# A change to a kernel

A Trainium2 kernel in raw Bass for eight cores. Each change is traced through the code before it is run; then its result is given, and at the end why.

## The inputs

From the reference program:

~~~python
D_MODEL = 1024
BATCH = 1
SEQ = 1024
DEPTH = 1
CHUNK = 64
LEFT_CHUNKS = 8
BAND = (LEFT_CHUNKS + 1) * CHUNK
REL_CLIP = 128
REL_TABLE = CHUNK + REL_CLIP
RWKV_HEAD_DIM = 64
RWKV_WIDTH = D_MODEL
RWKV_HEADS = RWKV_WIDTH // RWKV_HEAD_DIM
DECAY_LORA = 64
ICLR_LORA = 64
GATE_LORA = 160
RWKV_IN = 3 * RWKV_WIDTH + DECAY_LORA + ICLR_LORA + GATE_LORA
ATT_HEAD_DIM = 64
ATT_WIDTH = D_MODEL
ATT_HEADS = ATT_WIDTH // ATT_HEAD_DIM
IN_WIDTH = RWKV_IN + 3 * ATT_WIDTH + 2 * D_MODEL
MEM_TOKENS = 256
MEM_HEADS = 4
MEM_WIDTH = D_MODEL // 2
MEM_HEAD_DIM = MEM_WIDTH // MEM_HEADS
FFN_HIDDEN = ((8 * D_MODEL) // 3 + 255) // 256 * 256
NORM_EPS = 1e-6
GROUP_NORM_EPS = 64e-5
MASK_VALUE = -1e30
kernel_name = "hybrid_rwkv7_chunkattn_gated_block"
_drawn_inputs = setup_inputs
def setup_inputs(seed: int = 0) -> dict:
    key = jax.random.key(seed)
    ks = iter(jax.random.split(key, 48))
    def nrm(shape, scale):
        return jax.random.normal(next(ks), shape, jnp.float32) * scale
    def gain(width=D_MODEL):
        return 1.0 + nrm((DEPTH, width), 0.02)
    L = DEPTH
    return {
        "x": nrm((BATCH, SEQ, D_MODEL), 1.0),
        "mem": nrm((BATCH, MEM_TOKENS, D_MODEL), 1.0),
        "g_pre_mix": gain(),
        "g_post_mix": gain(),
        "w_in": nrm((L, D_MODEL, IN_WIDTH), D_MODEL ** -0.5),
        "shift_mix": jax.random.uniform(next(ks), (L, RWKV_IN), jnp.float32),
        "decay_base": jax.random.uniform(next(ks), (L, RWKV_WIDTH), jnp.float32, -6.0, -1.0),
        "decay_up": nrm((L, DECAY_LORA, RWKV_WIDTH), DECAY_LORA ** -0.5),
        "iclr_base": nrm((L, RWKV_WIDTH), 0.5),
        "iclr_up": nrm((L, ICLR_LORA, RWKV_WIDTH), ICLR_LORA ** -0.5),
        "gate_up": nrm((L, GATE_LORA, RWKV_WIDTH), GATE_LORA ** -0.5),
        "key_norm_scale": 0.85 + nrm((L, RWKV_WIDTH), 0.02),
        "key_iclr_scale": 1.0 + nrm((L, RWKV_WIDTH), 0.02),
        "bonus_scale": nrm((L, RWKV_HEADS, RWKV_HEAD_DIM), 0.1),
        "lnx_w": gain(RWKV_WIDTH),
        "lnx_b": nrm((L, RWKV_WIDTH), 0.02),
        "rel_bias": nrm((L, ATT_HEADS, REL_TABLE), 0.1),
        "w_branch_a": nrm((L, RWKV_WIDTH, D_MODEL), RWKV_WIDTH ** -0.5),
        "w_branch_b": nrm((L, ATT_WIDTH, D_MODEL), ATT_WIDTH ** -0.5),
        "w_out": nrm((L, D_MODEL, D_MODEL), D_MODEL ** -0.5),
        "g_pre_cross": gain(),
        "g_post_cross": gain(),
        "g_mem": gain(),
        "w_q_mem": nrm((L, D_MODEL, MEM_WIDTH), D_MODEL ** -0.5),
        "w_kv_mem": nrm((L, D_MODEL, 2 * MEM_WIDTH), D_MODEL ** -0.5),
        "w_o_mem": nrm((L, MEM_WIDTH, D_MODEL), MEM_WIDTH ** -0.5),
        "g_pre_ffn": gain(),
        "g_post_ffn": gain(),
        "w_ffn_in": nrm((L, D_MODEL, 2 * FFN_HIDDEN), D_MODEL ** -0.5),
        "w_ffn_out": nrm((L, FFN_HIDDEN, D_MODEL), FFN_HIDDEN ** -0.5),
    }
def setup_inputs(seed=0):
    import zlib
    import numpy as np
    out = dict(_drawn_inputs(seed))
    spreads = {}
    factors = {'g_post_mix': 3.771,
     'key_norm_scale': 3.572,
     'key_iclr_scale': 3.351,
     'lnx_w': 3.913,
     'lnx_b': 3.724,
     'rel_bias': 5.006,
     'g_pre_cross': 4.537,
     'g_post_cross': 12.656,
     'g_mem': 2.949,
     'g_pre_ffn': 3.923,
     'g_post_ffn': 26.455}
    for name, (base, spread) in spreads.items():
        noise = np.random.default_rng([zlib.crc32(name.encode()), seed]).standard_normal(out[name].shape)
        drawn = base * np.exp(spread * noise) if base else spread * noise
        out[name] = __import__('jax').numpy.asarray(drawn.astype(out[name].dtype))
    for name, factor in factors.items():
        out[name] = (out[name] * factor).astype(out[name].dtype)
    return out
~~~

## The kernel

This version passes the check below. Parts that the changes do not touch are left out, as marked.

~~~python
from contextlib import ExitStack
import numpy as np
import concourse.bass as bass
from concourse import mybir
F32 = mybir.dt.float32
F32R = mybir.dt.float32r
ALU = mybir.AluOpType
ACT = mybir.ActivationFunctionType
AX = mybir.AxisListType
P = 128
CORES = 8
D = 1024
SEQ = 1024
KT = D // P
NT = SEQ // P
HALF = 512
PAIRS = D // P
C = 64
NC = SEQ // C
OWN = SEQ - P
N = 64
# ... lines 22 to 25 left out
BAND = BANDT * P
# ... lines 27 to 30 left out
MEM = 256
MH = 4
FFN = 2816
FFT = FFN // P
FN = 352
EXP_HALF = 0.6065306597126334
EPS = 1e-6
GN_EPS = 64e-5
# ... lines 39 to 52 left out
Q_PRE = PAIRS * PP
# ... lines 54 to 59 left out
BLOCK_ORDER = [(name, i) for i in range(PAIRS) for name in PAIR_BLOCKS]
# ... lines 61 to 66 left out
RAWS, SPLITS = 2, 2
SQRT_SET, SIGMOID_SET, EXP_SET, SILU_SET = "sqrt_and_others", "sigmoid_and_others", "natural_log_exp_and_others", "silu_and_others"
# ... lines 69 to 89 left out
PLACES = {f"seq{n}": ["0"] for n in range(1, 15)}
# ... lines 91 to 107 left out
    scan, after = 1 <= i <= PAIRS, i >= 2
# ... lines 109 to 132 left out
    def sb(self, name, shape, dt=F32, ctx=None):
        return (ctx or self.ctx).enter_context(self.nc.sbuf_tensor(name, shape, dt))
    def sem(self, *names):
        found = [self.ctx.enter_context(self.nc.semaphore(n)) for n in names]
        return found if len(found) > 1 else found[0]
# ... lines 138 to 143 left out
        e.ident = e.consts[:, C_ID:C_ID + P]
# ... lines 145 to 148 left out
        e.sgate = e.sb("sig_gate", [P, 2, P])
        e.yb = e.sb("att_out", [P, PAIRS, P])
        e.sg = e.sb("gates", [P, 2, D])
        e.mem_k, e.mem_v = (e.sb(n, [P, SEQ]) for n in ("mem_k", "mem_v"))
        e.psum = ctx.enter_context(nc.psum_tensor("banks", [P, 8 * HALF], F32))
        e.ps = [e.psum[:, b * HALF:(b + 1) * HALF] for b in range(8)]
# ... lines 155 to 174 left out
        junk = e.sb("squares", [P, D], ctx=ctx)
        st = e.sb("stats", [P, 2, NT], ctx=ctx)
        ext = e.sb("ext", [2 * PAIRS, EXT], ctx=ctx)
        x_in = [e.sem(f"x_in{i}") for i in range(NT)]
        par_in, rel_in, squared, ms_made, sd_made, rs_made, x_normed, transposed, hi_made, lo_made, ext_made = e.sem(
            "par_in", "rel_in", "squared", "ms_made", "sd_made", "rs_made", "x_normed", "transposed", "hi_made", "lo_made", "ext_made")
        bank = lambda kt: e.ps[kt % 8]
        cols = lambda g: slice(g * HALF, (g + 1) * HALF)
# ... lines 183 to 268 left out
    done = sum(n for at, n in LEVELS_AT.items() if at < slot)
    return range(done, done + LEVELS_AT.get(slot, 0))
def mix_phase(e, mix):
    nc, d = e.nc, e.d
    sb = lambda name, shape, dt=F32: e.sb(name, shape, dt, mix)
# ... lines 274 to 296 left out
    st = sb("state", [P, 2, N])
    kT, vT, mask = (sb(n, [P, BAND]) for n in ("att_k", "att_v", "att_mask"))
    pr, bias = (sb(n, [P, 2, BAND]) for n in ("probs", "bias"))
    Bm = pr[:].rearrange("p j c -> p (j c)")[:, 0:SEQ].rearrange("p (t m) -> p t m", m=P)
    wide = lambda t: (t if isinstance(t, bass.AP) else t[:]).rearrange("p n k -> p (n k)")
    pT = [wide(T)[:, 0:BAND], wide(FA)[:, 0:BAND]]
    vtm = sb("att_v_tok", [P, BANDT, P])
    qT = sb("att_q", [P, P])
    top, less_top, sums, parts = (sb(n, [P, 2]) for n in ("att_max", "att_less_max", "att_sums", "att_parts"))
# ... lines 306 to 310 left out
    each = lambda ap, n: ap.rearrange("p (c t) -> p c t", t=1).broadcast_to([P, ap.shape[1], n])
# ... lines 312 to 345 left out
        for place in PLACES[name]:
            eng.wait_ge(filled[place], counts[place, name, i])
    def taken_out(eng, name, i):
        for place in PLACES[name]:
            eng.wait_ge(emptied[place], counts[place, name, i])
    def product_done(eng, name, i):
        place = PLACES[name][-1]
# ... lines 353 to 418 left out
        tt = nc.gpsimd.tensor_tensor
# ... lines 420 to 476 left out
    def _(pe):
        mm, tr = nc.tensor.matmul, nc.tensor.transpose
# ... lines 479 to 496 left out
        def step(name, i):
# ... lines 498 to 593 left out
            elif name in ("TV", "TB", "TQ", "TK"):
                src = {"TB": bt, "TK": kt_, "TQ": kq, "TV": vz}[name]
# ... lines 596 to 707 left out
    def _(act):
        go = nc.scalar.activation
# ... lines 710 to 726 left out
        def last_pair(name, i):
            part = int(name[-1]) if name[-1].isdigit() else 0
# ... lines 729 to 746 left out
        def scan(name, i):
            place = PLACES[name][0]
            filled_with(act, name, i)
            if name == "A":
                for q in range(BLK):
                    part = slice(q * B32, (q + 1) * B32)
# ... lines 753 to 769 left out
        def next_pair(name, i):
# ... lines 771 to 784 left out
            elif name in ("up0", "up1"):
                part = int(name[2])
# ... lines 787 to 847 left out
        def memory(name, i):
            part = int(name[-1]) if name[-1].isdigit() else 0
# ... lines 850 to 913 left out
    def _(vec):
        tt, ts, stt = nc.vector.tensor_tensor, nc.vector.tensor_scalar, nc.vector.scalar_tensor_tensor
        def shift(dst, mix_, name, i):
            src = two_of(name)
# ... lines 918 to 931 left out
        def last_pair(name, i):
            if name == "sc":
                vec.wait_ge(bias_masked, i)
                filled_with(vec, name, i)
                for j, place in ((0, U_), (1, "0")):
                    b = BANKS_OF[place][0]
                    nc.vector.tensor_tensor_reduce(out=pr[:, j], in0=e.psum[:, b * HALF:b * HALF + BAND], in1=bias[:, j], scale=1.0, scalar=-3e38, op0=ALU.add, op1=ALU.max,
                                                   accum_out=top[:, j:j + 1]).then_inc(emptied[place], 1)
# ... lines 940 to 968 left out
        def memory(name, i):
            part = int(name[-1]) if name[-1].isdigit() else 0
# ... lines 971 to 985 left out
        def levels(i, slot):
# ... lines 987 to 989 left out
            for s in cleared_at(slot):
                below, pairs = B32 - 1 - s, s // 2 + 1
                W = W_lane[:, 0:below * pairs].rearrange("p (i c) -> p i c", c=pairs)
                row = T_lane[:, s:s + 1, 0:pairs].broadcast_to([P, below, pairs])
# ... lines 994 to 997 left out
        def scan(name, i):
# ... lines 999 to 1007 left out
            elif name == "B":
                filled_with(vec, name, i)
                tt(Bs[:], by_chunk(two_of(name)), many(const(C_LOW, C), NB), ALU.mult).then_inc(emptied[T_], 1)
            elif name == "own":
                filled_with(vec, name, i)
                upto = const(C_UPEQ, C).rearrange("p (j a t) -> p j a t", j=1, a=1).broadcast_to([P, 2, 2, C])
                src = two_of(name).rearrange("p (j a t) -> p j a t", j=2, t=C)[:, :, 0:2]
                tt(own[:], src, upto, ALU.mult).then_inc(emptied[X_], 1)
# ... lines 1016 to 1026 left out
            elif name == "X32":
                filled_with(vec, name, i)
                ts(X32[:], by_chunk(two_of(name))[:, :, 0:B32], -1.0, None, ALU.mult).then_inc(emptied[T_], 1)
            elif name == "KE":
                filled_with(vec, name, i)
                taken_out(vec, "TK", i)
                tt(by_head(Km), by_head(Km), two_of(name).rearrange("p (j c k) -> p j c k", j=2, k=N), ALU.subtract).then_inc(emptied[X_], 1)
            elif name == "ownK":
                filled_with(vec, name, i)
                tt(Kr[:], own[:, :, 1], by_bank(two_of(name))[:, :, 0:C], ALU.subtract).then_inc(emptied[U_], 1)
            elif name == "ownQ":
                filled_with(vec, name, i)
                tt(Gr[:], by_bank(rt[:, (i - 1) % 2]), by_bank(two_of(name))[:, :, 0:C], ALU.subtract).then_inc(emptied[T_], 1)
            elif name == "QE":
                filled_with(vec, name, i)
                tt(GT[:].rearrange("p h c k -> p (h c) k"), many(const(C_EYE, N), NB), by_chunk(two_of(name)), ALU.subtract).then_inc(emptied[U_], 1)
            elif name == "H":
                filled_with(vec, name, i)
                scale = lam[:, (i - 1) % 3].rearrange("p (c h k) -> p h c k", h=2, k=1).broadcast_to([P, 2, NT, N])
                tt(H[:], two_of(name).rearrange("p (h c k) -> p h c k", h=2, k=N), scale, ALU.mult).then_inc(emptied[X_], 1)
        ts(om[:], e.par[:], -1.0, 1.0, ALU.mult, ALU.add).then_inc(om_made, 1)
# ... lines 1048 to 1076 left out
                if 1 <= i <= PAIRS:
                    levels(i, slot)
                for name in states[1:]:
                    state(name, i)
UNITS = [("wa", 8), ("wo", 8), ("cq", 4), ("co", 4)]
# ... lines 1082 to 1091 stand in the diff
    after = {}
    for k, u in enumerate(SPLIT_UNITS):
        if k >= SPLIT_RING:
            used = max([SPLIT_UNITS[k - SPLIT_RING]] + [w for w in WHOLE_UNITS if w <= u - RING])
            after.setdefault(used, []).append(k)
    return after
# ... lines 1098 to 1105 stand in the diff
        sb = lambda name, shape, dt=F32: e.sb(f"tail_{name}", shape, dt, ctx)
        ring = sb("w_ring", [P, RING, 2 * HALF])
# ... lines 1108 to 1137 stand in the diff
        width_of = lambda u: 2 * (FN if FFN_UNITS[0] <= u < FFN_UNITS[1] else HALF)
        def low_made(eng, k):
            eng.wait_ge(w_lo, k + 1)
        @block.sync
        def _(sp):
            def unit(u):
                if u >= RING:
                    if u - RING in WHOLE_UNITS:
                        sp.wait_ge(u_done, u - RING + 1)
                    else:
                        low_made(sp, SPLIT_UNITS.index(u - RING))
                f0, f1 = FFN_UNITS
                if f0 <= u < f1:
                    sp.dma_start(ring[:, u % RING, 0:2 * FN], d["ffn_units"][u - f0]).then_inc(u_in[u % RING], 16)
                else:
# ... lines 1153 to 1161 stand in the diff
            def unit(u, banks, lhs, width, kts, first, last_kt):
                to = e.ps[banks][:, 0:width]
                if u in WHOLE_UNITS:
                    pe.wait_ge(u_in[u % RING], 16 * (u // RING + 1))
                    for n, kt in enumerate(kts):
                        last = mm(to, lhs(kt), ring[:, u % RING, n * width:(n + 1) * width], start=kt == first, stop=kt == last_kt)
                else:
                    k = SPLIT_UNITS.index(u)
                    low_made(pe, k)
                    for n, kt in enumerate(kts):
                        hi, lo = lhs(kt)
                        w_high, w_low = (w[:, k % SPLIT_RING, n * width:(n + 1) * width] for w in (whi, wlo))
                        mm(to, hi, w_high, start=kt == first, stop=False)
# ... lines 1175 to 1186 stand in the diff
                        pe.wait_ge(ready, before + steps * (k // 4 + 1))
# ... lines 1188 to 1230 stand in the diff
                    pe.wait_ge(hidT_lo, n - 1)
                for k, t in enumerate(new_tiles(n)):
                    last = tr(e.ps[4 + n % 2][:, k * P:(k + 1) * P], hid[:, t * P:(t + 1) * P], e.ident)
                last.then_inc(hidT_mm, 1)
            for n in range(FFN // FN):
                if n >= 2:
                    pe.wait_ge(hid_made, n - 1)
# ... lines 1238 to 1252 stand in the diff
            def load_rows(rows, done):
                for n in rows:
                    act.dma_start(rowg[:, n % ROW_PLACES], bass.AP(tensor=d["g_rows"].tensor, offset=n * D, ap=[[0, P], [1, D]])).then_inc(done, 16)
            def split(k):
                u = SPLIT_UNITS[k]
                act.wait_ge(u_in[u % RING], 16 * (u // RING + 1))
# ... lines 1259 to 1343 stand in the diff
            def split(k):
                u = SPLIT_UNITS[k]
# ... lines 1346 to 1378 stand in the diff
            ts(gst[:, 0], gst[:, 0], -1.0 / N, None, ALU.mult).then_inc(gn, 1)
            gn_done("mean")
            tt(heads(y[:]), heads(y[:]), each(gst[:, 0], N), ALU.add).then_inc(gn, 1)
            gn_done("center")
# ... lines 1383 to 1442 stand in the diff
                vec.wait_ge(hidT_copied, n + 1)
# ... lines 1444 to 1466 stand in the diff
def units_of(w, width=HALF):
# ... lines 1468 to 1473 stand in the diff
    c[:, C_ID:C_ID + P] = r == t
    c[:, C_LOW:C_LOW + C] = t[:, :C] < r % C
    c[:, C_UPEQ:C_UPEQ + C] = r % C <= t[:, :C]
    c[:, C_EYE:C_EYE + N] = r % N == np.arange(N)[None, :]
# ... lines 1478 to 1481 left out
def inverse_start():
    row, pair = np.arange(B32)[:, None], np.arange(B32 // 2)[None, :]
    lanes = [row == 2 * pair + lane % B32 // NB for lane in range(P)]
    return np.stack(lanes).reshape(P, B32 * B32 // 2).astype(np.float32)
def attention_mask(core):
    row, col = np.arange(P)[:, None], np.arange(BAND)[None, :]
    seen = (col >= row // CH * CH) & (col < LEFT + (row // CH + 1) * CH) & (core * P + P - BAND + col >= 0)
    return np.where(seen, 0.0, MASKED).astype(np.float32)
def lay_out(i):
    a = {k: v[0] for k, v in i.items()}
    win = a["w_in"]
    cols = lambda s, n: win[:, s:s + n]
    base = 3 * D + 288
    r, k, v = (blocks_of(cols(n * D, D)) for n in range(3))
    aq, ak, av = (blocks_of(cols(base + n * D, D)) for n in range(3))
    lora = np.zeros((D, LORA_BLOCKS * P), win.dtype)
    lora[:, 0:288] = cols(3 * D, 288)
    by_name = {"k": k, "r": r, "v": v, "ak": ak, "av": av, "aq": aq}
# ... lines 1500 to 1506 stand in the diff
    gate_up[0], gate_up[1, :32] = a["gate_up"][:P], a["gate_up"][P:]
    lora_up = np.concatenate([a["decay_up"], a["iclr_up"]]).reshape(P, PAIRS, P).transpose(1, 0, 2)
    sm = a["shift_mix"]
    rows = np.stack([sm[0:D], sm[D:2 * D], sm[2 * D:3 * D], a["decay_base"], a["iclr_base"], a["key_norm_scale"], a["key_iclr_scale"], a["bonus_scale"].reshape(-1)])
# ... lines 1511 to 1538 left out
~~~

## The check

Each version is built for the chip and then run in the instruction-level simulator with its race detector on. The run must end, and the outputs must be finite and agree with the reference within bounds. A version can fail by a data race, a semaphore race, a deadlock, NaN or inf, wrong values, a read of memory that it has not written, or a refusal by the build. The simulator fills memory that was never written with NaN and refuses most reads of bytes that still belong to an earlier tile.

## Change 1, to the kernel above

~~~diff
--- before.py
+++ after.py
@@ -1082,10 +1082,11 @@
 UNITS += [(f"f{n}{s}", 4) for n in range(FFN // FN) for s in "gu"] + [("fd", FFT)]
 FIRST = {name: sum(k for _, k in UNITS[:n]) for n, (name, _) in enumerate(UNITS)}
 LAST = {name: FIRST[name] + k for name, k in UNITS}
+MIDDLE = {name: FIRST[name] + k // 2 for name, k in UNITS}
 N_UNITS = sum(k for _, k in UNITS)
 FFN_UNITS = (FIRST["f0g"], FIRST["fd"])
 RING, SPLIT_RING = 9, 4
-WHOLE = ("co",)
+WHOLE = ("cq", "co")
 SPLIT_UNITS = [u for name, k in UNITS if name not in WHOLE for u in range(FIRST[name], FIRST[name] + k)]
 WHOLE_UNITS = [u for name, k in UNITS if name in WHOLE for u in range(FIRST[name], FIRST[name] + k)]
 def splits_after():
@@ -1098,8 +1099,9 @@
 SPLITS_AFTER = splits_after()
 (ROW_LNW, ROW_LNB, ROW_POST_MIX, ROW_PRE_CROSS, ROW_POST_CROSS, ROW_PRE_FFN, ROW_POST_FFN) = range(7)
 GAIN_ROWS, ROW_PLACES = 7, 5
-NORM_ROWS = [n % ROW_PLACES for n in (ROW_POST_MIX, ROW_PRE_CROSS, ROW_POST_CROSS, ROW_PRE_FFN, ROW_POST_FFN)]
-GN_STEPS = ["sum", "mean", "center", "square", "var", "ms", "rs", "scale", "gain", "add"]
+GN_STEPS = ["sum", "mean", "center", "square", "var", "scale", "gain", "add"]
+(NORM_POST_MIX, NORM_PRE_CROSS, NORM_POST_CROSS, NORM_PRE_FFN, NORM_POST_FFN) = range(5)
+EARLY_DOWN = 4
 def tail_phase(e):
     nc, d = e.nc, e.d
     with ExitStack() as ctx:
@@ -1108,30 +1110,39 @@
         whi, wlo = (sb(n, [P, SPLIT_RING, 2 * HALF], F32R) for n in ("w_high", "w_low"))
         rowg = sb("gain_rows", [P, ROW_PLACES, D])
         x, tmp, mixed = (sb(n, [P, D]) for n in ("x_own", "scaled_rows", "merged"))
-        junk = tmp
+        both_gains, x_gained = sb("both_gains", [P, D]), sb("x_gained", [P, D])
         sg = e.sg
-        ahi, alo = (sb(n, [P, 2, KT, P], F32R) for n in ("act_high", "act_low"))
+        ahi, alo = (sb(n, [P, KT, P], F32R) for n in ("act_high", "act_low"))
+        hT = sb("cross_in_T", [P, KT, P])
         km, vm = e.mem_k[:].rearrange("p (h t) -> p h t", h=MH), e.mem_v[:].rearrange("p (t n) -> p t n", t=2)
-        q, qT, oT = sb("cross_q", [P, MH * P]), sb("cross_q_T", [P, MH, P]), sb("cross_out", [P, MH, P])
-        pr, pT = sb("cross_probs", [P, MH, MEM]), sb("cross_probs_T", [P, MH * 2, P])
+        qT, oT = sb("cross_q_T", [P, MH, P]), sb("cross_out", [P, MH, P])
+        pr, pT = sb("cross_probs", [P, MH, MEM]), sb("cross_probs_T", [P, MH, 2 * P])
         hid = sb("ffn_hidden", [P, FFN])
         gup = hid[:, 0:2 * D].rearrange("p (t d) -> p t d", t=2)
         hid_hi, hid_lo = (sb(n, [P, FFT, P], F32R) for n in ("ffn_hidden_high", "ffn_hidden_low"))
-        st, gst, sm = sb("stats", [P, 16]), sb("group_stats", [P, 4, 2 * PAIRS]), sb("cross_small", [P, 4, MH])
+        st, gst, sm = sb("norm_stats", [P, 5, 5]), sb("group_stats", [P, 4, 2 * PAIRS]), sb("cross_small", [P, 4, MH])
+        eps = sb("eps", [P, 2])
         u_in = [e.sem(f"u_in{s}") for s in range(RING)]
         w_hi, w_lo, bonus_made, y_gated, scaled_b = e.sem("u_high", "u_low", "bonus_made", "y_gated", "scaled_b")
         yT_lo, mT_lo, hT_lo, hidT_lo = e.sem("yT_low", "mT_low", "hT_low", "hidT_low")
         u_done, rows_in, rows_in2, rows_in3, gup_in, x_in, out_done = e.sem("u_done", "rows_in", "rows2_in", "rows3_in", "gup_in", "x_own_in", "out_done")
-        n_sq, n_ms, n_root, n_rs, n_scaled, x_made, xn_made = e.sem("n_sq", "n_ms", "n_root", "n_rs", "n_scaled", "residual_made", "xn_made")
-        gn, gn_root, gate_mm = e.sem("gn", "gn_root", "gate_mm")
+        eps_set, n_sq, x_made, hx_made, gains_made = e.sem("eps_set", "n_sq", "residual_made", "hx_made", "gains_made")
+        gained_rows, gained_u, out_made, final_gained = e.sem("gained_rows", "gained_u", "out_made", "final_gained")
+        gn, gn_ln, gn_root, gate_mm = e.sem("gn", "gn_ln", "gn_root", "gate_mm")
         yT_mm, yT_copied, merged, mT_mm, mT_copied, hT_mm, hT_copied = e.sem("yT_mm", "yT_copied", "merges", "mT_mm", "mT_copied", "hT_mm", "hT_copied")
-        q_copied, qT_mm, qT_copied, s_mm, s_max, s_exp, s_norm, pT_mm, pT_copied, o_mm, o_copied = e.sem(
-            "q_copied", "qT_mm", "qT_copied", "s_mm", "s_max", "s_exp", "s_norm", "pT_mm", "pT_copied", "o_mm", "o_copied")
+        cT_mm, q_mm, qT_copied, s_mm, s_max, s_exp, s_norm, pT_mm, pT_copied, o_mm, o_copied, s_sums = e.sem(
+            "cT_mm", "q_mm", "qT_copied", "s_mm", "s_max", "s_exp", "s_norm", "pT_mm", "pT_copied", "o_mm", "o_copied", "s_sums")
+        cT_copied = e.sem("cT_copied0", "cT_copied1")
         silu, hid_made, hidT_mm, hidT_copied = e.sem("silu_made", "hid_made", "hidT_mm", "hidT_copied")
         span = lambda b, n: e.psum[:, b * HALF:b * HALF + n]
         wide = lambda t: (t if isinstance(t, bass.AP) else t[:]).rearrange("p k t -> p (k t)")
         heads = lambda ap: ap.rearrange("p (h n) -> p h n", n=N)
         each = lambda ap, n: ap.rearrange("p (c t) -> p c t", t=1).broadcast_to([P, ap.shape[1], n])
+        half = lambda h: slice(h * HALF, (h + 1) * HALF)
+        gain_row = lambda n: rowg[:, n % ROW_PLACES]
+        s_bank, q_bank, pT_bank = (6, 7, 3, 2), (4, 5, 4, 5), (0, 1, 4, 5)
+        stat = lambda n, what: st[:, n, what:what + 1]
+        (SUM0, SUM1, BIAS, LOG, RS) = range(5)
         tiles_after = [(n + 1) * FN // P for n in range(FFN // FN)]
         new_tiles = lambda n: range(tiles_after[n - 1] if n else 0, tiles_after[n])
         block = ctx.enter_context(nc.Block())
@@ -1153,9 +1164,10 @@
                     sp.dma_start(ring[:, u % RING], d["units"][u if u < f0 else u - (f1 - f0)]).then_inc(u_in[u % RING], 16)
             for u in range(N_UNITS):
                 unit(u)
-            sp.wait_ge(x_made, 3)
-            sp.dma_start(e.out, x[:]).then_inc(out_done, 16)
-            sp.wait_ge(out_done, 16)
+            for h in range(2):
+                sp.wait_ge(out_made, h + 1)
+                sp.dma_start(e.out[:, half(h)], x[:, half(h)]).then_inc(out_done, 16)
+            sp.wait_ge(out_done, 32)
         @block.tensor
         def _(pe):
             mm, tr = nc.tensor.matmul, nc.tensor.transpose
@@ -1175,12 +1187,14 @@
                         mm(to, lo, w_high, start=False, stop=False)
                         last = mm(to, hi, w_low, start=False, stop=kt == last_kt)
                 last.then_inc(u_done, 1)
+            def gemm_unit(name, n, bank, lhs, kts):
+                side, k = divmod(n, kts // 2)
+                unit(FIRST[name] + n, bank + side, lhs, HALF, (2 * k, 2 * k + 1), 0, kts - 1)
             def gemm(name, bank, lhs, kts, ready=None, before=0):
-                for n in range(LAST[name] - FIRST[name]):
-                    k = n // 2
-                    if ready and n % 4 == 0:
-                        pe.wait_ge(ready, before + n // 4 + 1)
-                    unit(FIRST[name] + n, bank + n % 2, lhs, HALF, (2 * k, 2 * k + 1), 0, kts - 1)
+                for n in range(kts):
+                    if ready and n < kts // 2 and n % 2 == 0:
+                        pe.wait_ge(ready, before + n // 2 + 1)
+                    gemm_unit(name, n, bank, lhs, kts)
             def transposed(src, ready, before, done, steps=1):
                 for k in range(KT):
                     if k % 4 == 0:
@@ -1188,43 +1202,62 @@
                     last = tr(span(0, D)[:, k * P:(k + 1) * P], src[:, k * P:(k + 1) * P], e.ident)
                     if k % 4 == 3:
                         last.then_inc(done, 1)
-            place = lambda n: lambda kt: (ahi[:, n, kt], alo[:, n, kt])
+            place = lambda kt: (ahi[:, kt], alo[:, kt])
             pe.wait_ge(gup_in, 16)
             for h in range(2):
-                cols = slice(h * HALF, (h + 1) * HALF)
-                mm(e.ps[h], e.sgate[:, 0], gup[:, 0, cols], start=True, stop=False)
-                last = mm(e.ps[h], e.sgate[0:32, 1], gup[0:32, 1, cols], start=False, stop=True)
+                mm(e.ps[h], e.sgate[:, 0], gup[:, 0, half(h)], start=True, stop=False)
+                last = mm(e.ps[h], e.sgate[0:32, 1], gup[0:32, 1, half(h)], start=False, stop=True)
             last.then_inc(gate_mm, 1)
             transposed(e.y_tok, y_gated, 0, yT_mm)
-            gemm("wa", 2, place(0), KT, yT_lo)
+            gemm("wa", 2, place, KT, yT_lo)
             transposed(mixed, merged, 0, mT_mm, 2)
-            gemm("wo", 2, place(0), KT, mT_lo)
-            transposed(tmp, xn_made, 0, hT_mm)
-            for n in range(4):
-                if n % 2 == 0:
-                    pe.wait_ge(hT_lo, n // 2 + 1)
-                unit(FIRST["cq"] + n, 4, place(1), HALF, (2 * n, 2 * n + 1), 0, KT - 1)
-            pe.wait_ge(q_copied, 1)
+            gemm("wo", 2, place, KT, mT_lo)
+            transposed(tmp, hx_made, 0, cT_mm)
+            def queries(h):
+                if h >= 2:
+                    pe.wait_ge(qT_copied, h - 1)
+                for kt in range(KT):
+                    u = FIRST["cq"] + kt // 2
+                    if h == 0 and kt % 2 == 0:
+                        pe.wait_ge(u_in[u % RING], 16 * (u // RING + 1))
+                    if h == 0 and kt % 4 == 0:
+                        pe.wait_ge(cT_copied[kt // 4], 1)
+                    last = mm(e.ps[q_bank[h]][:, 0:P], ring[:, u % RING, kt % 2 * HALF + h * P:kt % 2 * HALF + (h + 1) * P], hT[:, kt], start=kt == 0, stop=kt == KT - 1)
+                    if h == MH - 1 and kt % 2 == 1:
+                        last.then_inc(u_done, 1)
+                if h < MH - 1:
+                    last.then_inc(q_mm, 1)
+            def scores(h):
+                pe.wait_ge(qT_copied, h + 1)
+                if h == 2:
+                    pe.wait_ge(x_made, 1)
+                mm(e.ps[s_bank[h]][:, 0:MEM], qT[:, h], km[:, h], start=True, stop=True).then_inc(s_mm, 1)
+            def probs_T(h):
+                pe.wait_ge(s_norm, h + 1)
+                for t in range(2):
+                    last = tr(e.ps[pT_bank[h]][:, t * P:(t + 1) * P], pr[:, h, t * P:(t + 1) * P], e.ident)
+                last.then_inc(pT_mm, 1)
+            def attended(h):
+                pe.wait_ge(pT_copied, h + 1)
+                for t in range(2):
+                    last = mm(e.ps[6 + h // 2][:, h % 2 * P:(h % 2 + 1) * P], vm[:, t, h * P:(h + 1) * P], pT[:, h, t * P:(t + 1) * P], start=t == 0, stop=t == 1, skip_group_check=True)
+                last.then_inc(o_mm, 1)
+            queries(0)
+            queries(1)
             for h in range(MH):
-                last = tr(e.ps[5][:, h * P:(h + 1) * P], q[:, h * P:(h + 1) * P], e.ident)
-            last.then_inc(qT_mm, 1)
-            pe.wait_ge(qT_copied, 1)
+                scores(h)
+                if h + 2 < MH:
+                    queries(h + 2)
+            probs_T(0)
+            probs_T(1)
             for h in range(MH):
-                last = mm(span(6, 2 * HALF)[:, h * MEM:(h + 1) * MEM], qT[:, h], km[:, h], start=True, stop=True, skip_group_check=True)
-            last.then_inc(s_mm, 1)
-            pe.wait_ge(s_norm, 2)
-            for h in range(MH):
-                for t in range(2):
-                    last = tr(span(0, 2 * HALF)[:, (2 * h + t) * P:(2 * h + t + 1) * P], pr[:, h, t * P:(t + 1) * P], e.ident)
-            last.then_inc(pT_mm, 1)
-            pe.wait_ge(pT_copied, 1)
-            for h in range(MH):
-                for t in range(2):
-                    last = mm(e.ps[2][:, h * P:(h + 1) * P], vm[:, t, h * P:(h + 1) * P], pT[:, 2 * h + t], start=t == 0, stop=t == 1, skip_group_check=True)
-            last.then_inc(o_mm, 1)
-            pe.wait_ge(o_copied, 1)
-            gemm("co", 4, lambda kt: oT[:, kt], MH)
-            transposed(tmp, xn_made, 2, hT_mm)
+                attended(h)
+                if h + 2 < MH:
+                    probs_T(h + 2)
+            for n in range(MH):
+                pe.wait_ge(o_copied, 1 + n % 2)
+                gemm_unit("co", n, 4, lambda kt: oT[:, kt], MH)
+            transposed(tmp, hx_made, 2, hT_mm)
             def hidden_T(n):
                 pe.wait_ge(hid_made, n + 1)
                 if n >= 2:
@@ -1238,15 +1271,16 @@
                 for s, b in (("g", n % 2 * 2), ("u", n % 2 * 2 + 1)):
                     for k in range(4):
                         if n == 0 and s == "g" and k % 2 == 0:
-                            pe.wait_ge(hT_lo, 3 + k // 2)
-                        unit(FIRST[f"f{n}{s}"] + k, b, place(0), FN, (2 * k, 2 * k + 1), 0, KT - 1)
+                            pe.wait_ge(hT_lo, 1 + k // 2)
+                        unit(FIRST[f"f{n}{s}"] + k, b, place, FN, (2 * k, 2 * k + 1), 0, KT - 1)
                 if n:
                     hidden_T(n - 1)
-            hidden_T(FFN // FN - 1)
             for n in range(FFT):
-                k = n // 2
-                pe.wait_ge(hidT_lo, min(m for m in range(FFN // FN) if tiles_after[m] >= 2 * k + 2) + 1)
-                unit(FIRST["fd"] + n, 6 + n % 2, lambda kt: (hid_hi[:, kt], hid_lo[:, kt]), HALF, (2 * k, 2 * k + 1), 0, FFT - 1)
+                if n == EARLY_DOWN:
+                    hidden_T(FFN // FN - 1)
+                if n < FFT // 2:
+                    pe.wait_ge(hidT_lo, min(m for m in range(FFN // FN) if tiles_after[m] >= 2 * n + 2) + 1)
+                gemm_unit("fd", n, 6, lambda kt: (hid_hi[:, kt], hid_lo[:, kt]), FFT)
         @block.scalar
         def _(act):
             go = nc.scalar.activation
@@ -1259,85 +1293,86 @@
                 if k >= SPLIT_RING:
                     act.wait_ge(u_done, SPLIT_UNITS[k - SPLIT_RING] + 1)
                 go(whi[:, k % SPLIT_RING, 0:width_of(u)], ring[:, u % RING, 0:width_of(u)], ACT.Copy).then_inc(w_hi, 1)
-            def used(name):
-                for u in range(FIRST[name], LAST[name]):
+            def used(name, units=None):
+                for u in range(FIRST[name], LAST[name]) if units is None else [FIRST[name] + n for n in units]:
                     for k in SPLITS_AFTER.get(u, ()):
                         split(k)
-            def high_of(n, src, ready, before, done):
+            def high_of(src, ready, before, done):
                 for h in range(2):
-                    cols = slice(h * HALF, (h + 1) * HALF)
                     act.wait_ge(ready, before + h + 1)
-                    go(wide(ahi[:, n])[:, cols], src[:, cols], ACT.Copy).then_inc(done, 1)
-            def root(n):
-                act.wait_ge(n_ms, n + 1)
-                go(st[:, 5 + n:6 + n], st[:, n:n + 1], ACT.Sqrt).then_inc(n_root, 1)
-            def squares_of(n, src):
-                if n:
-                    act.wait_ge(n_sq, n)
-                go(junk[:], src, ACT.Square, accum_out=st[:, n:n + 1]).then_inc(n_sq, 1)
+                    go(wide(ahi)[:, half(h)], src[:, half(h)], ACT.Copy).then_inc(done, 1)
+            def factor(n, sums, bias):
+                act.wait_ge(n_sq, 4 * n + 2)
+                go(stat(n, LOG), sums, ACT.Ln, scale=1.0 / D, bias=bias).then_inc(n_sq, 1)
+                act.wait_ge(n_sq, 4 * n + 3)
+                go(stat(n, RS), stat(n, LOG), ACT.Exp, scale=-0.5).then_inc(n_sq, 1)
+            def factor_of_product(n, name, bank):
+                act.wait_ge(u_done, MIDDLE[name])
+                go(mixed[:, half(0)], span(bank, HALF), ACT.Square, accum_out=stat(n, SUM0)).then_inc(n_sq, 1)
+                act.wait_ge(n_sq, 4 * n + 1)
+                go(stat(n, BIAS), stat(n, SUM0), ACT.Identity, scale=1.0 / D, bias=eps[:, 0:1])
+                act.wait_ge(u_done, LAST[name])
+                go(mixed[:, half(1)], span(bank + 1, HALF), ACT.Square, accum_out=stat(n, SUM1)).then_inc(n_sq, 1)
+                factor(n, stat(n, SUM1), stat(n, BIAS))
+            def factor_of_residual(n):
+                act.wait_ge(x_made, n // 2 + 1)
+                go(mixed[:], x[:], ACT.Square, accum_out=stat(n, SUM1)).then_inc(n_sq, 2)
+                factor(n, stat(n, SUM1), eps[:, 0:1])
             act.dma_start(gup[:], d["gate_up2"]).then_inc(gup_in, 16)
             load_rows((ROW_LNB, ROW_LNW), rows_in)
-            nc.scalar.preload_act_table_set(SQRT_SET)
-            act.wait_ge(gn, GN_STEPS.index("ms") + 1)
-            go(gst[:, 2], gst[:, 1], ACT.Sqrt).then_inc(gn_root, 1)
+            nc.scalar.preload_act_table_set(EXP_SET)
+            act.wait_ge(eps_set, 2)
+            act.wait_ge(gn, GN_STEPS.index("var") + 1)
+            go(gst[:, 2], gst[:, 1], ACT.Ln, scale=1.0 / N, bias=eps[:, 1:2]).then_inc(gn_ln, 1)
+            act.wait_ge(gn_ln, 1)
+            go(gst[:, 3], gst[:, 2], ACT.Exp, scale=-0.5).then_inc(gn_root, 1)
             for k in range(SPLIT_RING):
                 split(k)
             act.dma_start(x[:], d["x_win"][OWN:, :]).then_inc(x_in, 16)
             load_rows((ROW_POST_MIX, ROW_PRE_CROSS, ROW_POST_CROSS), rows_in2)
-            high_of(0, span(0, D), yT_mm, 0, yT_copied)
+            high_of(span(0, D), yT_mm, 0, yT_copied)
             used("wa")
             act.wait_ge(y_gated, 2)
             load_rows(range(ROW_PLACES, GAIN_ROWS), rows_in3)
             act.wait_ge(u_done, LAST["wa"])
-            high_of(0, span(0, D), mT_mm, 0, mT_copied)
+            high_of(span(0, D), mT_mm, 0, mT_copied)
             used("wo")
-            act.wait_ge(u_done, LAST["wo"])
-            squares_of(0, span(2, D))
-            root(0)
-            act.wait_ge(x_made, 1)
-            squares_of(1, x[:])
-            root(1)
-            high_of(1, span(0, D), hT_mm, 0, hT_copied)
-            nc.scalar.preload_act_table_set(EXP_SET)
+            act.wait_ge(mT_mm, 2)
+            factor_of_product(NORM_POST_MIX, "wo", 2)
+            act.wait_ge(cT_mm, 1)
+            go(wide(hT)[:, half(0)], span(0, HALF), ACT.Copy).then_inc(cT_copied[0], 1)
+            factor_of_residual(NORM_PRE_CROSS)
+            act.wait_ge(n_sq, 4 * NORM_PRE_CROSS + 4)
+            for h in range(MH):
+                act.wait_ge(s_max, 2 * h + 2)
+                go(pr[:, h], e.ps[s_bank[h]][:, 0:MEM], ACT.Exp, scale=stat(NORM_PRE_CROSS, RS), bias=sm[:, 1, h:h + 1], accum_out=sm[:, 2, h:h + 1]).then_inc(s_exp, 1)
+            for h in range(MH):
+                act.wait_ge(pT_mm, h + 1)
+                go(pT[:, h], e.ps[pT_bank[h]][:, 0:2 * P], ACT.Copy).then_inc(pT_copied, 1)
             used("cq")
-            act.wait_ge(u_done, LAST["cq"])
-            go(q[:], e.ps[4], ACT.Copy, scale=float(P) ** -0.5).then_inc(q_copied, 1)
-            act.wait_ge(qT_mm, 1)
-            go(wide(qT), e.ps[5], ACT.Copy).then_inc(qT_copied, 1)
-            act.wait_ge(s_max, 2)
-            for h in range(MH):
-                go(pr[:, h], span(6, D)[:, h * MEM:(h + 1) * MEM], ACT.Exp, bias=sm[:, 1, h:h + 1], accum_out=sm[:, 2, h:h + 1]).then_inc(s_exp, 1)
-            act.wait_ge(pT_mm, 1)
-            go(wide(pT), span(0, D), ACT.Copy).then_inc(pT_copied, 1)
-            act.wait_ge(o_mm, 1)
-            go(wide(oT), e.ps[2], ACT.Copy).then_inc(o_copied, 1)
-            nc.scalar.preload_act_table_set(SQRT_SET)
+            factor_of_product(NORM_POST_CROSS, "co", 4)
+            high_of(span(0, D), hT_mm, 0, hT_copied)
             used("co")
-            act.wait_ge(u_done, LAST["co"])
-            squares_of(2, span(4, D))
-            root(2)
-            act.wait_ge(x_made, 2)
-            squares_of(3, x[:])
-            root(3)
+            used("f0g", (0,))
+            factor_of_residual(NORM_PRE_FFN)
             nc.scalar.preload_act_table_set(SILU_SET)
-            high_of(0, span(0, D), hT_mm, 2, hT_copied)
+            act.wait_ge(n_sq, 4 * NORM_PRE_FFN + 4)
             def hidden_T(n):
                 of = new_tiles(n)
                 act.wait_ge(hidT_mm, n + 1)
                 go(hid_hi[:, of[0]:of[-1] + 1].rearrange("p k t -> p (k t)"), span(4 + n % 2, len(of) * P), ACT.Copy).then_inc(hidT_copied, 1)
             for n in range(FFN // FN):
-                used(f"f{n}g")
+                used(f"f{n}g", None if n else range(1, 4))
                 act.wait_ge(u_done, LAST[f"f{n}g"])
-                go(hid[:, n * FN:(n + 1) * FN], span(n % 2 * 2, FN), ACT.Silu).then_inc(silu, 1)
+                go(hid[:, n * FN:(n + 1) * FN], span(n % 2 * 2, FN), ACT.Silu, scale=stat(NORM_PRE_FFN, RS)).then_inc(silu, 1)
                 used(f"f{n}u")
                 if n:
                     hidden_T(n - 1)
+            nc.scalar.preload_act_table_set(EXP_SET)
+            used("fd", range(EARLY_DOWN - 2))
             hidden_T(FFN // FN - 1)
-            nc.scalar.preload_act_table_set(SQRT_SET)
-            used("fd")
-            act.wait_ge(u_done, LAST["fd"])
-            squares_of(4, span(6, D))
-            root(4)
+            used("fd", range(EARLY_DOWN - 2, FFT))
+            factor_of_product(NORM_POST_FFN, "fd", 6)
         @block.vector
         def _(vec):
             tt, ts, stt = nc.vector.tensor_tensor, nc.vector.tensor_scalar, nc.vector.scalar_tensor_tensor
@@ -1346,33 +1381,32 @@
                 part = slice(0, width_of(u))
                 vec.wait_ge(w_hi, k + 1)
                 tt(wlo[:, k % SPLIT_RING, part], ring[:, u % RING, part], whi[:, k % SPLIT_RING, part].bitcast(F32), ALU.subtract).then_inc(w_lo, 1)
-            def used(name, n=None):
-                for u in range(FIRST[name], LAST[name]) if n is None else [FIRST[name] + n]:
+            def used(name, units=None):
+                for u in range(FIRST[name], LAST[name]) if units is None else [FIRST[name] + n for n in units]:
                     for k in SPLITS_AFTER.get(u, ()):
                         split(k)
-            def low_of(n, src, high, before, done):
+            def low_of(src, high, before, done):
                 for h in range(2):
-                    cols = slice(h * HALF, (h + 1) * HALF)
                     vec.wait_ge(high, before + h + 1)
-                    tt(wide(alo[:, n])[:, cols], src[:, cols], wide(ahi[:, n])[:, cols].bitcast(F32), ALU.subtract).then_inc(done, 1)
-            def norm_scale(n):
-                vec.wait_ge(n_sq, n + 1)
-                ts(st[:, n:n + 1], st[:, n:n + 1], 1.0 / D, EPS, ALU.mult, ALU.add).then_inc(n_ms, 1)
-                vec.wait_ge(n_root, n + 1)
-                nc.vector.reciprocal(st[:, n:n + 1], st[:, 5 + n:6 + n]).then_inc(n_rs, 1)
-                vec.wait_ge(n_rs, n + 1)
-            def add_normed(n, src):
-                norm_scale(n)
-                stt(out=tmp[:], in0=src, scalar=st[:, n:n + 1], in1=rowg[:, NORM_ROWS[n]], op0=ALU.mult, op1=ALU.mult).then_inc(n_scaled, 1)
-                vec.wait_ge(n_scaled, n // 2 + 1)
-                tt(x[:], x[:], tmp[:], ALU.add).then_inc(x_made, 1)
-            def normed(n):
-                norm_scale(n)
+                    tt(wide(alo)[:, half(h)], src[:, half(h)], wide(ahi)[:, half(h)].bitcast(F32), ALU.subtract).then_inc(done, 1)
+            def next_input(n, bank):
                 for h in range(2):
-                    cols = slice(h * HALF, (h + 1) * HALF)
-                    stt(out=tmp[:, cols], in0=x[:, cols], scalar=st[:, n:n + 1], in1=rowg[:, NORM_ROWS[n], cols], op0=ALU.mult, op1=ALU.mult).then_inc(xn_made, 1)
+                    vec.wait_ge(n_sq, 4 * n + 1 + h)
+                    if h == 0:
+                        vec.wait_ge(gains_made, n + 2)
+                    tt(tmp[:, half(h)], span(bank + h, HALF), both_gains[:, half(h)], ALU.mult).then_inc(gained_rows, 1)
+                vec.wait_ge(n_sq, 4 * n + 4)
+                for h in range(2):
+                    vec.wait_ge(gained_rows, n + h + 1)
+                    stt(out=tmp[:, half(h)], in0=tmp[:, half(h)], scalar=stat(n, RS), in1=x_gained[:, half(h)], op0=ALU.mult, op1=ALU.add).then_inc(hx_made, 1)
+            def residual(n, bank, row):
+                tt(mixed[:], span(bank, D), gain_row(row), ALU.mult).then_inc(gained_u, 1)
+                vec.wait_ge(gained_u, n // 2 + 1)
+                stt(out=x[:], in0=mixed[:], scalar=stat(n, RS), in1=x[:], op0=ALU.mult, op1=ALU.add).then_inc(x_made, 1)
             def gn_done(name):
                 vec.wait_ge(gn, GN_STEPS.index(name) + 1)
+            nc.vector.memset(eps[:, 0:1], EPS).then_inc(eps_set, 1)
+            nc.vector.memset(eps[:, 1:2], GN_EPS).then_inc(eps_set, 1)
             y = e.y_tok
             nc.vector.reduce_sum(gst[:, 0], heads(y[:]), AX.X).then_inc(gn, 1)
             gn_done("sum")
@@ -1383,60 +1417,73 @@
             tt(tmp[:], y[:], y[:], ALU.mult).then_inc(gn, 1)
             gn_done("square")
             nc.vector.reduce_sum(gst[:, 1], heads(tmp[:]), AX.X).then_inc(gn, 1)
-            gn_done("var")
-            ts(gst[:, 1], gst[:, 1], 1.0 / N, GN_EPS, ALU.mult, ALU.add).then_inc(gn, 1)
             vec.wait_ge(gn_root, 1)
-            nc.vector.reciprocal(gst[:, 3], gst[:, 2]).then_inc(gn, 1)
-            gn_done("rs")
             tt(heads(y[:]), heads(y[:]), each(gst[:, 3], N), ALU.mult).then_inc(gn, 1)
             vec.wait_ge(rows_in, 16 * 2)
             gn_done("scale")
-            tt(y[:], y[:], rowg[:, ROW_LNW], ALU.mult).then_inc(gn, 1)
+            tt(y[:], y[:], gain_row(ROW_LNW), ALU.mult).then_inc(gn, 1)
             vec.wait_ge(bonus_made, 2)
             gn_done("gain")
             tt(y[:], y[:], mixed[:], ALU.add).then_inc(gn, 1)
             vec.wait_ge(gate_mm, 1)
-            vec.wait_ge(gn, len(GN_STEPS))
+            gn_done("add")
             for h in range(2):
-                cols = slice(h * HALF, (h + 1) * HALF)
-                tt(y[:, cols], span(h, HALF), y[:, cols], ALU.mult).then_inc(y_gated, 1)
+                tt(y[:, half(h)], span(h, HALF), y[:, half(h)], ALU.mult).then_inc(y_gated, 1)
             for k in range(SPLIT_RING):
                 split(k)
-            low_of(0, span(0, D), yT_copied, 0, yT_lo)
+            low_of(span(0, D), yT_copied, 0, yT_lo)
             for h in range(2):
-                cols = slice(h * HALF, (h + 1) * HALF)
-                tt(sg[:, 1, cols], span(4 + h, HALF), sg[:, 1, cols], ALU.mult).then_inc(scaled_b, 1)
+                tt(sg[:, 1, half(h)], span(4 + h, HALF), sg[:, 1, half(h)], ALU.mult).then_inc(scaled_b, 1)
             used("wa")
-            vec.wait_ge(u_done, LAST["wa"])
-            vec.wait_ge(scaled_b, 2)
             for h in range(2):
-                cols = slice(h * HALF, (h + 1) * HALF)
-                tt(mixed[:, cols], span(2 + h, HALF), sg[:, 0, cols], ALU.mult).then_inc(merged, 1)
+                vec.wait_ge(u_done, (MIDDLE, LAST)[h]["wa"])
+                vec.wait_ge(scaled_b, h + 1)
+                tt(mixed[:, half(h)], span(2 + h, HALF), sg[:, 0, half(h)], ALU.mult).then_inc(merged, 1)
                 vec.wait_ge(merged, 2 * h + 1)
-                tt(mixed[:, cols], mixed[:, cols], sg[:, 1, cols], ALU.add).then_inc(merged, 1)
-            low_of(0, span(0, D), mT_copied, 0, mT_lo)
+                tt(mixed[:, half(h)], mixed[:, half(h)], sg[:, 1, half(h)], ALU.add).then_inc(merged, 1)
+            low_of(span(0, D), mT_copied, 0, mT_lo)
             used("wo")
-            vec.wait_ge(x_in, 16)
-            vec.wait_ge(rows_in2, 16 * 3)
-            add_normed(0, span(2, D))
-            vec.wait_ge(x_made, 1)
-            normed(1)
-            low_of(1, span(0, D), hT_copied, 0, hT_lo)
+            next_input(NORM_POST_MIX, 2)
+            vec.wait_ge(cT_mm, 2)
+            nc.vector.tensor_copy(wide(hT)[:, half(1)], span(1, HALF)).then_inc(cT_copied[1], 1)
+            residual(NORM_POST_MIX, 2, ROW_POST_MIX)
+            def query(h):
+                if h < MH - 1:
+                    vec.wait_ge(q_mm, h + 1)
+                else:
+                    vec.wait_ge(u_done, LAST["cq"])
+                ts(qT[:, h], e.ps[q_bank[h]][:, 0:P], float(P) ** -0.5, None, ALU.mult).then_inc(qT_copied, 1)
+            def largest(h):
+                vec.wait_ge(s_mm, h + 1)
+                nc.vector.reduce_max(sm[:, 0, h:h + 1], e.ps[s_bank[h]][:, 0:MEM], AX.X).then_inc(s_max, 1)
+                vec.wait_ge(s_max, 2 * h + 1)
+                vec.wait_ge(n_sq, 4 * NORM_PRE_CROSS + 4)
+                ts(sm[:, 1, h:h + 1], sm[:, 0, h:h + 1], stat(NORM_PRE_CROSS, RS), -1.0, ALU.mult, ALU.mult).then_inc(s_max, 1)
+            def probabilities(h):
+                vec.wait_ge(s_exp, h + 1)
+                nc.vector.reciprocal(sm[:, 3, h:h + 1], sm[:, 2, h:h + 1]).then_inc(s_sums, 1)
+                vec.wait_ge(s_sums, h + 1)
+                ts(pr[:, h], pr[:, h], sm[:, 3, h:h + 1], None, ALU.mult).then_inc(s_norm, 1)
+            query(0)
+            query(1)
+            largest(0)
+            query(2)
+            largest(1)
+            query(3)
+            largest(2)
+            probabilities(0)
+            largest(3)
+            for h in range(1, MH):
+                probabilities(h)
+            for g in range(2):
+                vec.wait_ge(o_mm, 2 * g + 2)
+                nc.vector.tensor_copy(wide(oT[:, 2 * g:2 * g + 2]), e.ps[6 + g][:, 0:2 * P]).then_inc(o_copied, 1)
             used("cq")
-            vec.wait_ge(s_mm, 1)
-            nc.vector.reduce_max(sm[:, 0], span(6, D).rearrange("p (h m) -> p h m", m=MEM), AX.X).then_inc(s_max, 1)
-            vec.wait_ge(s_max, 1)
-            ts(sm[:, 1], sm[:, 0], -1.0, None, ALU.mult).then_inc(s_max, 1)
-            vec.wait_ge(s_exp, MH)
-            nc.vector.reciprocal(sm[:, 3], sm[:, 2]).then_inc(s_norm, 1)
-            vec.wait_ge(s_norm, 1)
-            tt(pr[:], pr[:], each(sm[:, 3], MEM), ALU.mult).then_inc(s_norm, 1)
+            next_input(NORM_POST_CROSS, 4)
+            low_of(span(0, D), hT_copied, 0, hT_lo)
             used("co")
-            vec.wait_ge(rows_in3, 16 * 2)
-            add_normed(2, span(4, D))
-            vec.wait_ge(x_made, 2)
-            normed(3)
-            low_of(0, span(0, D), hT_copied, 2, hT_lo)
+            used("f0g", (0,))
+            residual(NORM_POST_CROSS, 4, ROW_POST_CROSS)
             def hidden_T(n):
                 of = new_tiles(n)
                 part = lambda t: t[:, of[0]:of[-1] + 1].rearrange("p k t -> p (k t)")
@@ -1444,23 +1491,39 @@
                 tt(part(hid_lo), span(4 + n % 2, len(of) * P), part(hid_hi).bitcast(F32), ALU.subtract).then_inc(hidT_lo, 1)
             for n in range(FFN // FN):
                 part = hid[:, n * FN:(n + 1) * FN]
-                used(f"f{n}g")
+                used(f"f{n}g", None if n else range(1, 4))
                 used(f"f{n}u")
                 if n:
                     hidden_T(n - 1)
                 vec.wait_ge(silu, n + 1)
                 vec.wait_ge(u_done, LAST[f"f{n}u"])
-                tt(part, span(n % 2 * 2 + 1, FN), part, ALU.mult).then_inc(hid_made, 1)
+                stt(out=part, in0=span(n % 2 * 2 + 1, FN), scalar=stat(NORM_PRE_FFN, RS), in1=part, op0=ALU.mult, op1=ALU.mult).then_inc(hid_made, 1)
+            used("fd", range(EARLY_DOWN - 2))
             hidden_T(FFN // FN - 1)
-            used("fd")
-            add_normed(4, span(6, D))
+            used("fd", range(EARLY_DOWN - 2, FFT))
+            for h in range(2):
+                vec.wait_ge(n_sq, 4 * NORM_POST_FFN + 1 + h)
+                tt(tmp[:, half(h)], span(6 + h, HALF), gain_row(ROW_POST_FFN)[:, half(h)], ALU.mult).then_inc(final_gained, 1)
+            vec.wait_ge(n_sq, 4 * NORM_POST_FFN + 4)
+            for h in range(2):
+                vec.wait_ge(final_gained, h + 1)
+                stt(out=x[:, half(h)], in0=tmp[:, half(h)], scalar=stat(NORM_POST_FFN, RS), in1=x[:, half(h)], op0=ALU.mult, op1=ALU.add).then_inc(out_made, 1)
         @block.gpsimd
         def _(pool):
             tt = nc.gpsimd.tensor_tensor
             tt(heads(mixed[:]), heads(e.v_own[:]), each(e.bonus[:], N), ALU.mult).then_inc(bonus_made, 1)
             pool.wait_ge(rows_in, 16 * 2)
             pool.wait_ge(bonus_made, 1)
-            tt(mixed[:], mixed[:], rowg[:, ROW_LNB], ALU.add).then_inc(bonus_made, 1)
+            tt(mixed[:], mixed[:], gain_row(ROW_LNB), ALU.add).then_inc(bonus_made, 1)
+            pool.wait_ge(rows_in2, 16 * 3)
+            tt(both_gains[:], gain_row(ROW_POST_MIX), gain_row(ROW_PRE_CROSS), ALU.mult).then_inc(gains_made, 1)
+            pool.wait_ge(x_in, 16)
+            tt(x_gained[:], x[:], gain_row(ROW_PRE_CROSS), ALU.mult).then_inc(gains_made, 1)
+            pool.wait_ge(hx_made, 2)
+            pool.wait_ge(rows_in3, 16 * 2)
+            tt(both_gains[:], gain_row(ROW_POST_CROSS), gain_row(ROW_PRE_FFN), ALU.mult).then_inc(gains_made, 1)
+            pool.wait_ge(x_made, 1)
+            tt(x_gained[:], x[:], gain_row(ROW_PRE_FFN), ALU.mult).then_inc(gains_made, 1)
 def blocks_of(w):
     k, n = w.shape
     return w.reshape(k // P, P, n // P, P).transpose(2, 1, 0, 3)
@@ -1468,6 +1531,8 @@
     k, n = w.shape
     u = w.reshape(k // (2 * P), 2, P, n // width, width).transpose(0, 3, 2, 1, 4)
     return u.reshape(-1, P, 2 * width)
+def by_side(w):
+    return np.concatenate([units_of(w[:, n:n + HALF]) for n in range(0, w.shape[1], HALF)])
 def constants():
     c = np.zeros((P, C_N), np.float32)
     r, t = np.arange(P)[:, None], np.arange(P)[None, :]
@@ -1500,7 +1565,7 @@
     pairs = np.stack([by_name[n] for n in PAIR_BLOCKS], 1).reshape(-1, P, KT, P)
     w_ffn, w_kv = a["w_ffn_in"], a["w_kv_mem"]
     mix_units = [units_of(cols(base + 3 * D, D)), units_of(cols(base + 4 * D, D)), units_of(a["w_branch_b"])]
-    units = [units_of(a["w_branch_a"]), units_of(a["w_out"]), units_of(a["w_q_mem"]), units_of(a["w_o_mem"]), units_of(a["w_ffn_out"])]
+    units = [by_side(a["w_branch_a"]), by_side(a["w_out"]), units_of(a["w_q_mem"]), by_side(a["w_o_mem"]), by_side(a["w_ffn_out"])]
     ffn = np.stack([w_ffn[:, :FFN].reshape(D, FFN // FN, FN), w_ffn[:, FFN:].reshape(D, FFN // FN, FN)], 2).reshape(D, 2 * FFN)
     ffn_units = units_of(ffn, FN).reshape(KT // 2, 2 * FFN // FN, P, 2 * FN).transpose(1, 0, 2, 3).reshape(-1, P, 2 * FN)
     gate_up = np.zeros((2, P, D), win.dtype)
~~~

### Trace

1. Hunks in order.
   - Constants: `MIDDLE`, `cq` joins `WHOLE`, shorter `GN_STEPS`, norm indices 0 to 4, `EARLY_DOWN`.
   - Buffers: `ahi`/`alo` halved, `q` gone; `both_gains`, `x_gained`, `hT`, `eps`, `norm_stats` added; many new semaphores.
   - SP: output leaves in two halves.
   - PE: side-major `gemm_unit`; queries produced transposed; per-head scores, probabilities and outputs in banks 0 to 7; `fd` starts before the last `hidden_T`.
   - ACT: Ln/Exp replaces Sqrt, squares per bank, `n_sq` counts four per norm.
   - DVE: `next_input`, `residual`, per-head softmax.
   - Pool: gain products.
   - Host: `by_side`.

2. Unit layout. `wa` has 8 units; `divmod(n, 4)` gives side 0 for n=0..3 and side 1 for n=4..7, kts (2k, 2k+1). `by_side` concatenates the left columns' units, then the right's. `fd`: 22 units, 11 per side, K=2816 giving 11 units per side. `co`: 4 units, kts 0,1 then 2,3, per side. `MIDDLE["wo"]`=8+4=12, the `u_done` value once bank 2 is finished. The layouts agree.

3. Can the split schedule hang? Units: wa 0-7, wo 8-15, cq 16-19, co 20-23, f0g 24-27, f0u 28. `SPLIT_UNITS[16]`=24. k=16: max(12) → after 12. k=17, u=25: whole units ≤16, so after 16; k=18 after 17; k=19 after 18; k=20, u=28: max(24, 19)=24. Loading unit 25 waits `u_done` ≥17, which `queries(3)` gives at kt=1, when the other heads have already read the slot. k=20 is issued in `used("f0g", (0,))` and waits `u_done` ≥25; unit 24 needs only `hT_lo` ≥1 and split 16, both issued earlier on ACT and DVE. No cycle.

4. `n_sq`. Product: Square (4n+1), Square (4n+2), Ln, Exp = 4. Residual: `then_inc(n_sq, 2)`, Ln, Exp = 4. ACT runs n=0,1,2,3,4 in order, and only ACT increments. `factor_of_residual` waits `x_made` n//2+1: 1 for n=1, 2 for n=3. `next_input` waits 4n+1+h, then 4n+4. Counts agree.

5. Does Ln read a stale BIAS? The Identity into `stat(n, BIAS)` has no increment. Behind it on ACT come a Square of 512 columns that increments to 4n+2, and Ln waits for 4n+2. The Trainium skill calls the ScalarE queue strict FIFO, and its measured stale-scalar case on the Vector engine is removed by an intervening op or a semaphore; here a later instruction's completion is waited for. It closes, though it leans on in-order completion.

6. `mixed` as scratch. PE reads it for the mT transposes; ACT waits `mT_mm` ≥2 before Square. DVE's `residual(0)` writes it after n_sq ≥4 in `next_input`. ACT's next write waits `x_made` ≥1, incremented by the stt that last reads it. For n=2, DVE waits n_sq ≥12 before rewriting; ACT waits `x_made` ≥2 for n=3. Ordered.

7. `x` and gains. Pool reads x for `x_gained` and DVE waits `gains_made` ≥2 before `residual(0)` writes x. Pool's second pair waits `hx_made` ≥2 (first `both_gains` and `x_gained` reads done) and `x_made` ≥1; DVE waits `gains_made` ≥4 before `residual(2)`. The removed DVE waits on `x_in`, `rows_in2` and `rows_in3` are carried by Pool's waits behind those counts. `gained_rows` is waited at 1,2 then 3,4; `gained_u` at 1, then 2. Row places 0 and 1 are overwritten only after `y_gated` ≥2, which follows LNW's and LNB's readers.

8. Cross phase. PE order: q0 q1 s0 q2 s1 q3 s2 s3. DVE: query0, query1, largest0 (s_mm 1), query2, largest1 (s_mm 2), query3 (`u_done` 20), largest2, probabilities0, largest3. Each wait on PE is met by an earlier PE item; largest0 also needs n_sq 8, which needs `x_made` 1, already issued.
   - Banks: q0/q2 in 4, and `queries(2)` waits `qT_copied` ≥1; q1/q3 in 5, waiting ≥2.
   - Scores in 6,7,3,2; head 2 waits `x_made` ≥1, so wo's product in 2,3 is consumed.
   - `probs_T` in 0,1,4,5: bank 0/1's cT copies were waited through `cT_copied`, and bank 4/5's query reads through `qT_copied` 3 and 4.
   - `attended` 0,1 in bank 6, after exp 0 through `s_norm`; 2,3 in bank 7. DVE copies bank 6 after `o_mm` ≥2 while PE writes bank 7.
   - The second start in bank 6 clears bits of a finished group, which the Trainium skill's PSUM page says leaves the data.
   - `co` into 4,5 waits `o_copied`, after the pT copies of 4,5.

9. `s_max`: two increments per head, DVE waits 2h+1, ACT 2h+2; a single incrementing engine. `hT`: both halves are written by ACT and DVE under separate semaphores, waited at kt=0 and kt=4. `lhsT` = the 128 weight columns and rhs = `hT[:, kt]` give q already transposed, fp32 on both sides.

10. Values. tmp = u·g_post·g_pre·rs + x·g_pre, that is, the residual times the gain without the second rs. Cross restores it with Exp's `scale=RS` and bias −max·rs; FFN restores it once in Silu's scale and once in the stt. Group norm: Ln(sum/64+eps), Exp(−0.5·) gives the reciprocal root into `gst[:, 3]`, awaited by `gn_root`. `eps` is awaited by `eps_set` ≥2.

11. FFN. f0g writes bank 0 after `hT_lo` ≥1, the read of bank 0; f0u writes bank 1 after ≥2. `hidden_T(0)` writes bank 4 after `hid_made` ≥1, later than `residual(2)`'s read of 4,5 on DVE. `tiles_after` = 2,5,8,11,13,16,19,22; fd n=3 needs 8 tiles, m=2, `hidT_lo` ≥3. `used("fd", range(2))` waits for fd 0 and 1, which PE issues before `hidden_T(7)`; fd 2,3 use splits keyed on f7u. fd 4, after `hidden_T(7)`, uses the split keyed on fd 0. No cycle. Final: banks 6,7 are read by DVE at n_sq 17 and 18, after ACT's reads; `x` halves go out on `out_made` 1 and 2, and `out_done` 32 is the total.

12. Space: −4 −4 (`ahi`, `alo`) −2 (`q`) +12 = about +2 KiB per partition. The printed tail buffers sum to roughly 165 KiB and the printed persistent ones add about 21, with some left out; below 208 as far as visible. Operands: Pool touches SBUF only, each DVE op has one PSUM tensor, and pointer scalars are [P,1] fp32.

13. The riskiest access is Ln's read of the unsignalled BIAS, closed by FIFO behind the Square and the wait on 4n+2. Hidden space and table-set contents remain small risks. A pass is expected.

Verdict before the run: it passes the check (chance of passing: 85 in 100).

### Result

The version passed the check. It also gave the right result on a Trainium2 chip.

## Why change 1 passed

A near version failed with a data race:

~~~text
PsumBankConflict: PSUM bank conflict (core 0): DVE READ(banks) and the earlier Activation READ(banks) both use PSUM bank 2, partitions 0-31, and nothing orders them: the earlier instruction is Activation instruction #522 and engine DVE is only synchronized with Activation instructions through #521.
Prior Instruction I-10829 : ACT Activation wait:S[u_done]>=12 out=[dt.float32@tail_merged_set:[[1024, 128], [1, 512]], dt.float32@tail_norm_stats_set:[[25, 128], [1, 1]]] in=[dt.float32@banks_set+1024:[[4096, 128], [1, 512]], 0, 1, 0] func=ActivationFunctionType.Square  update:S[n_sq]++1
[cut]
~~~

From that version to this one (the hunks that bear on the fault; 4 others are left out):

~~~diff
--- before.py
+++ after.py
@@ -1387,7 +1390,7 @@
                     vec.wait_ge(high, before + h + 1)
                     tt(wide(alo)[:, half(h)], src[:, half(h)], wide(ahi)[:, half(h)].bitcast(F32), ALU.subtract).then_inc(done, 1)
-            def next_input(n, name, bank):
+            def next_input(n, bank):
                 for h in range(2):
-                    vec.wait_ge(u_done, (MIDDLE, LAST)[h][name])
+                    vec.wait_ge(n_sq, 4 * n + 1 + h)
                     if h == 0:
                         vec.wait_ge(gains_made, n + 2)
@@ -1441,7 +1444,7 @@
             low_of(span(0, D), mT_copied, 0, mT_lo)
             used("wo")
-            next_input(NORM_POST_MIX, "wo", 2)
+            next_input(NORM_POST_MIX, 2)
             vec.wait_ge(cT_mm, 2)
-            nc.vector.tensor_copy(wide(hT)[:, half(1)], span(1, HALF)).then_inc(cT_copied, 1)
+            nc.vector.tensor_copy(wide(hT)[:, half(1)], span(1, HALF)).then_inc(cT_copied[1], 1)
             residual(NORM_POST_MIX, 2, ROW_POST_MIX)
             def query(h):
@@ -1477,5 +1480,5 @@
                 nc.vector.tensor_copy(wide(oT[:, 2 * g:2 * g + 2]), e.ps[6 + g][:, 0:2 * P]).then_inc(o_copied, 1)
             used("cq")
-            next_input(NORM_POST_CROSS, "co", 4)
+            next_input(NORM_POST_CROSS, 4)
             low_of(span(0, D), hT_copied, 0, hT_lo)
             used("co")
@@ -1500,5 +1503,5 @@
             used("fd", range(EARLY_DOWN - 2, FFT))
             for h in range(2):
-                vec.wait_ge(u_done, (MIDDLE, LAST)[h]["fd"])
+                vec.wait_ge(n_sq, 4 * NORM_POST_FFN + 1 + h)
                 tt(tmp[:, half(h)], span(6 + h, HALF), gain_row(ROW_POST_FFN)[:, half(h)], ALU.mult).then_inc(final_gained, 1)
             vec.wait_ge(n_sq, 4 * NORM_POST_FFN + 4)
~~~

The easiest place to break is the product left in two PSUM banks, because ACT and DVE both read it. ACT's `factor_of_product` squares bank 2 after `act.wait_ge(u_done, MIDDLE[name])`, that is 8 + 4 = 12. DVE's `next_input` multiplies the same bank by `both_gains`.

In the near version DVE waited on `(MIDDLE, LAST)[h][name]`, the same `u_done` count of 12. Both reads were released together and nothing ordered them. The message names the ACT Square, I-10829 (`wait:S[u_done]>=12`, `update:S[n_sq]++1`), against a DVE read of bank 2. It does not print the DVE instruction; the bank and the wait that the repair changes point to the first multiply of `next_input`.

In this version `vec.wait_ge(n_sq, 4 * n + 1 + h)` holds DVE until the Square of that bank has signalled: 1 and 2 for banks 2 and 3, 9 and 10 for banks 4 and 5. The final loop does the same at 17 and 18 for banks 6 and 7. `residual` reads only after `n_sq` reaches 4n + 4.

The deciding rule is that two engines may not use one bank and quadrant at once, reads included. The Trainium skill's PSUM page states it, and the message reports it for two reads of bank 2 that nothing orders. That splitting `cT_copied` avoids mixed ACT and DVE increments is not run.

The trace in hindsight. The forecast was right. Step 4 (`next_input` waits 4n+1+h) and step 11 ("after ACT's reads") hold the deciding wait. The trace spelled out the bank order only for banks 6 and 7, and step 13 ranked the BIAS read as riskiest.

Step 8 reaches a true order but names too weak a wait at "`co` into 4,5 waits `o_copied`, after the pT copies of 4,5". The first `co` unit waits only `o_copied` ≥1, which follows `o_mm` ≥2, which implies only `pT_copied` ≥2, the copies of banks 0 and 1. Banks 4 and 5 are closed by `pe.wait_ge(pT_copied, h + 1)` at 3 and 4 in `attended(2)` and `attended(3)`.

The pass settles the space doubt of step 12, which rested on left-out lines.

To carry over. When a change lets ACT and DVE both read a matmul result straight from PSUM, check that one engine waits for the other's read of that bank. A shared wait on the matmul's own count orders neither read.
